# A change to a kernel

A Trainium2 kernel in raw Bass. Each change is traced through the code before it is run; then its result is given, and at the end why.

## The inputs

From the reference program:

~~~python
D_MODEL = 1024
BATCH = 1
SEQ = 256
DEPTH = 1
DEC_BATCH = 8
DEC_SEQ = 4
PAST_LEN = 2048
PAGE_SIZE = 128
N_META = 16
EPS = 1e-6
NEG_INF = -1e30
A_HEADS = 8
A_KV_HEADS = 2
A_HEAD_DIM = 64
A_GROUP = A_HEADS // A_KV_HEADS
WINDOW = 128
ATTN_BLOCK = 128
ROPE_THETA = 500000.0
ROPE_DIM = A_HEAD_DIM // 4
META_PAD = ATTN_BLOCK - N_META
B_HEADS = 4
B_KEY_DIM = 64
B_VAL_DIM = 128
GATE_RANK = 16
GATE_NORMALIZER = 16.0
GLA_CHUNK = 64
PEER_HEADS = 8
PEER_KEYS = 128
PEER_EXPERTS = PEER_KEYS * PEER_KEYS
PEER_QDIM = 128
PEER_HALF = PEER_QDIM // 2
PEER_TOPK = 16
PEER_BLOCK = 256
A_Q_WIDTH = A_HEADS * A_HEAD_DIM
A_KV_WIDTH = A_KV_HEADS * A_HEAD_DIM
B_QK_WIDTH = B_HEADS * B_KEY_DIM
B_V_WIDTH = B_HEADS * B_VAL_DIM
PROJ_SIZES = (A_Q_WIDTH, A_KV_WIDTH, A_KV_WIDTH, B_QK_WIDTH, B_QK_WIDTH, B_V_WIDTH, B_V_WIDTH, GATE_RANK, D_MODEL, D_MODEL)
PROJ_COLS = sum(PROJ_SIZES)
kernel_name = 'hybrid_swa_gla_peer_step'
_drawn_inputs = setup_inputs
def setup_inputs(seed: int = 0) -> dict:
    key = jax.random.key(seed)
    ks = jax.random.split(key, 21)
    def nrm(k, shape, scale):
        return jax.random.normal(k, shape, jnp.float32) * scale
    return {
        'x_prompt': nrm(ks[0], (BATCH, SEQ, D_MODEL), 1.0),
        'x_sample': nrm(ks[1], (DEC_BATCH, DEC_SEQ, D_MODEL), 1.0),
        'cache_k_window': nrm(ks[2], (DEPTH, DEC_BATCH, WINDOW, A_KV_HEADS, A_HEAD_DIM), 1.0),
        'cache_v_window': nrm(ks[3], (DEPTH, DEC_BATCH, WINDOW, A_KV_HEADS, A_HEAD_DIM), 1.0),
        'state_gla': nrm(ks[4], (DEPTH, DEC_BATCH, B_HEADS, B_KEY_DIM, B_VAL_DIM), 0.5),
        'meta_tokens': nrm(ks[5], (N_META, D_MODEL), 1.0),
        'g_norm_mix': 1.0 + nrm(ks[6], (DEPTH, D_MODEL), 0.05),
        'w_in': nrm(ks[7], (DEPTH, D_MODEL, PROJ_COLS), D_MODEL ** -0.5),
        'w_gate_up': nrm(ks[8], (DEPTH, GATE_RANK, B_QK_WIDTH), GATE_RANK ** -0.5),
        'b_gate': nrm(ks[9], (DEPTH, B_QK_WIDTH), 0.1),
        'attn_sinks': nrm(ks[10], (DEPTH, A_HEADS), 0.5),
        'g_gla_norm': 1.0 + nrm(ks[11], (DEPTH, B_VAL_DIM), 0.05),
        'w_branch_a': nrm(ks[12], (DEPTH, A_Q_WIDTH, D_MODEL), A_Q_WIDTH ** -0.5),
        'w_branch_b': nrm(ks[13], (DEPTH, B_V_WIDTH, D_MODEL), B_V_WIDTH ** -0.5),
        'w_out': nrm(ks[14], (DEPTH, D_MODEL, D_MODEL), D_MODEL ** -0.5),
        'g_norm_ffn': 1.0 + nrm(ks[15], (DEPTH, D_MODEL), 0.05),
        'w_peer_q': nrm(ks[16], (DEPTH, D_MODEL, PEER_HEADS * PEER_QDIM), D_MODEL ** -0.5),
        'peer_sub_keys': nrm(ks[17], (DEPTH, PEER_HEADS, 2, PEER_KEYS, PEER_HALF), PEER_HALF ** -0.5),
        'peer_u': nrm(ks[18], (DEPTH, PEER_EXPERTS, D_MODEL), D_MODEL ** -0.5),
        'peer_v': nrm(ks[19], (DEPTH, PEER_EXPERTS, D_MODEL), PEER_HEADS ** -0.5),
        'g_norm_final': 1.0 + nrm(ks[20], (D_MODEL,), 0.05),
    }
def setup_inputs(seed=0):
    import zlib
    import numpy as np
    out = dict(_drawn_inputs(seed))
    spreads = {}
    factors = {'attn_sinks': 8.0}
    for name, (base, spread) in spreads.items():
        noise = np.random.default_rng([zlib.crc32(name.encode()), seed]).standard_normal(out[name].shape)
        drawn = base * np.exp(spread * noise) if base else spread * noise
        out[name] = __import__('jax').numpy.asarray(drawn.astype(out[name].dtype))
    for name, factor in factors.items():
        out[name] = (out[name] * factor).astype(out[name].dtype)
    return out
~~~

## The kernel

This version passes the check below. Parts that the changes do not touch are left out, as marked.

~~~python
from contextlib import ExitStack
import numpy as np
import concourse.bass as bass
from concourse import mybir
F32 = mybir.dt.float32
F32R = mybir.dt.float32r
I32 = mybir.dt.int32
U32 = mybir.dt.uint32
ALU = mybir.AluOpType
ACT = mybir.ActivationFunctionType
AX_X = mybir.AxisListType.X
P = 128
D = 1024
KT = D // P
SEQ, META, DEC_B, DEC_T = 256, 16, 8, 4
SAMP = DEC_B * DEC_T
PAST, META_PAD, WINDOW = 2048, 112, 128
AH, AKV, AD = 8, 2, 64
AG = AH // AKV
ROPE = AD // 4
THETA = 500000.0
BH, BK, BV = 4, 64, 128
# ... lines 23 to 30 left out
A, B, C = 0, 1, 2
COL = (0, 128, 256)
ROWS = (128, 128, SAMP + META)
OUTS = (128, 128, SAMP)
NT = 304
NO = 288
TILES = (A, B, C)
ORDER = (C, A, B)
Q0, K0, QB0, KB0, VB0, GB0, LR0, GA0, GR0 = 0, 512, 768, 1024, 1280, 1792, 2304, 2320, 3344
CST = dict(ident=128, cos=3 * ROPE, sin=3 * ROPE // 2, mask_a=176, mask_b=256, mask_s=320, gla=128, gla_s=SAMP,
           reset=NT, hsel=AH, batch=DEC_B * SAMP, batch_rows=DEC_B, iota=TOPK, rowsel=8, gcol=16, slots=4 * 32,
           quad=128)
CST_AT, _n = {}, 0
for _name, _w in CST.items():
# ... lines 45 to 51 stand in the diff
    inv = np.float32(THETA) ** (-np.arange(0, ROPE, 2, dtype=np.float32) / np.float32(ROPE))
    r = np.arange(P)
    pos = np.stack([META + r, META + 128 + r, np.where(r < SAMP, PAST + r % DEC_T, r - SAMP)], 1)
    ang = pos.astype(np.float32)[:, :, None] * inv.astype(np.float32)
    cos, sin = np.cos(ang).astype(np.float32), np.sin(ang).astype(np.float32)
    c["cos"][:] = np.concatenate([cos, cos], 2).reshape(P, -1)
    c["sin"][:] = sin.reshape(P, -1)
    q = r[:, None]
    key = np.arange(176)[None]
    own = key <= q
    meta = (key >= 160) & (q <= META_PAD + key - 160)
    c["mask_a"][:] = np.where(np.where(key < 128, own, meta), 0.0, NEG)
    key = np.arange(256)[None]
    c["mask_b"][:] = np.where(np.where(key < 128, key >= q, key - 128 <= q), 0.0, NEG)
    step = q % DEC_T
    for grp in range(2):
        key = np.arange(160)[None]
        new = (key - 128) // DEC_T == grp * 4 + q // 32
        new = new & ((key - 128) % DEC_T <= step)
        c["mask_s"][:, grp * 160:grp * 160 + 160] = np.where(np.where(key < 128, key >= step, new), 0.0, NEG)
    i = np.arange(P)[None]
    c["gla"][:] = (q <= i) & (q // CHUNK == i // CHUNK)
    i = np.arange(SAMP)[None]
# ... lines 75 to 77 left out
    b, i = np.arange(DEC_B)[:, None], np.arange(SAMP)[None]
    c["batch"][:] = (i // DEC_T == b).reshape(1, -1)
    c["batch_rows"][:] = q // DEC_T == np.arange(DEC_B)[None]
    c["iota"][:] = np.arange(TOPK)
    c["hsel"][:] = q // DEC_T % AH == np.arange(AH)[None]
    c["rowsel"][:] = q % 8 == np.arange(8)[None]
    c["gcol"][:] = q // 8 == np.arange(16)[None]
# ... lines 85 to 92 stand in the diff
    jobs += [("hT2.0", "v"), ("hT2.1", "v"), ("kv1", "a"), ("kv2", "a"), ("lrT", "v")]
    jobs += [(f"qc{j}", "a") for j in range(AG)]
    jobs += [(f"q{t}", "a") for t in TILES]
    jobs += [(f"vbT{h}", "a") for h in range(BH)] + [("ld0", "v"), ("ld1", "v")]
    jobs += [(f"kT{t}", "v") for t in TILES] + [(f"qT{t}", "a") for t in TILES]
    jobs += [(f"gb{h}", "v") for h in range(BH)] + [(f"vb{t}", "a") for t in TILES]
    jobs += [("kb0", "v"), ("kb1", "v"), ("qb0", "v"), ("qb1", "v")]
# ... lines 100 to 110 left out
    for m in range(KT):
# ... lines 112 to 115 left out
    jobs += [(f"wo{n}.{A}", "v") for n in range(2)] + [("list0", "v")] + [(f"wo{n}.{B}", "v") for n in range(2)]
    jobs += [(f"h2T{A}.{half}", "a") for half in range(2)] + [("pq1", "a"), ("ps1", "a")]
    jobs += [(f"h2T{B}.{half}", "a") for half in range(2)]
    return jobs
JOBS = psum_jobs()
AT = {name: i for i, (name, _) in enumerate(JOBS)}
DRAINS = {"v": [n for n, e in JOBS if e == "v"], "a": [n for n, e in JOBS if e == "a"]}
ORDINAL = {n: i + 1 for e in "va" for i, n in enumerate(DRAINS[e])}
DRAINER = dict(JOBS)
RING = 3
# ... lines 126 to 128 left out
UNIT_AT = {n: i for i, (n, _) in enumerate(UNITS)}
NS = 8
GROUPS = 32
N_UNITS = 9
TILE_OF = (C, A, A, A, A, B, B, B, B)
NQ = N_UNITS * GROUPS
SUM_BANK = {C: 4, A: 6, B: 4}
# ... lines 136 to 146 left out
WORK_ORDINAL = {n: i + 1 for e in "va" for i, n in enumerate(WORK_DRAINS[e])}
def hybrid_step(nc, x_prompt, x_sample, cache_k, cache_v, state_gla, meta_tokens, g_mix, w_in, w_gate_up, b_gate,
                sinks, g_gla, w_a, w_b, w_out, g_ffn, w_pq, sub_keys, peer_uv, g_final, cst_in,
                y_prompt, y_sample, nk_prompt, nv_prompt, ns_prompt, nk_sample, nv_sample, ns_sample):
    with ExitStack() as ctx:
        def row_bytes(shape):
            return -(-4 * int(np.prod(shape[1:])) // 32) * 32
        def place(at, *tensors):
            found = []
            for name, shape, *dt in tensors:
                found.append(nc.alloc_sbuf_tensor_at(name, shape, *(dt or [F32]), offset=at))
                at += row_bytes(shape)
            assert at <= SB_END, (tensors[-1], at)
            return found, at
        def sem(name):
            return ctx.enter_context(nc.semaphore(name))
        ps = ctx.enter_context(nc.psum_tensor("ps", [P, 8, 512], F32))
        (cst, x, hT, gvec, gT, gffn, stat, xqc, gq, gfq, cstat, fst, keys), at = place(
            SB_BASE, ("cst", [P, CST_COLS]), ("x", [P, 2, D]), ("hT", [P, KT, NT]), ("gvec", [19, P]), ("gT", [P, 19]),
            ("gffn", [P, D]), ("stat", [P, 4, 4]), ("xqc", [P, 256]), ("gq", [P, 256]), ("gfq", [P, 256]),
            ("cstat", [P, 4]), ("fst", [P, 3, 4, 4]), ("keys", [P, PH, P]))
        ring_at = at
        (ring, mT, yaT, ybT), room_at = place(at, ("ring", [P, RING, 4096]), ("mT", [P, KT, NT]),
                                              ("yaT", [P, AG, NT]), ("ybT", [P, BH, NT]))
        mt_at = ring_at + 4 * RING * 4096
        (qkv, qT, kz, kTs, kcT, vc, sinkb, sinkr, sinkt, soft, softs, qs, qzs, pss, pz, pnT, ya, vb, gate, wgu,
         lrT, eb, bcum, kt, ket, qh, atm, ats, ke, s0, oss), at = place(
            room_at, ("qkv", [P, 3, 768]), ("qT", [P, AG, NT]), ("kz", [P, AKV, NT]), ("kTs", [P, SAMP]),
            ("kcT", [P, DEC_B, P]), ("vc", [P, DEC_B, P]), ("sinkb", [P, AH]), ("sinkr", [P, 1]),
            ("sinkt", [P, AH]), ("soft", [P, 6, AH]), ("softs", [P, 6, 2]), ("qs", [P, 2, P]),
            ("qzs", [P, DEC_B, P]), ("pss", [P, 2, 160]), ("pz", [P, 2, 4 * P]), ("pnT", [SAMP, 2, P]),
            ("ya", [P, 512]), ("vb", [P, 3, 512]), ("gate", [P, BH, NO]),
            ("wgu", [RANK, 256]), ("lrT", [RANK, NT]), ("eb", [P, 2, NT]), ("bcum", [P, 2, NT]),
            ("kt", [P, 2, NT]), ("ket", [P, 2, NT]), ("qh", [P, BH, NT]), ("atm", [P, 2, BH, P]),
            ("ats", [SAMP, BH, SAMP]), ("ke", [P, 3, 2, P]), ("s0", [P, 2, DEC_B, BV]), ("oss", [P, 3, 4, BH]))
        (kc,), _ = place(at, ("kc", [P, DEC_B, P]))
        (st,), at = place(at, ("st", [P, 5, 2, BV]))
        (hrow, xc), _ = place(at, ("hrow", [P, 3, D]), ("xc", [P, D]))
        (ropet, so, sm, pT), _ = place(at, ("ropet", [P, 10, 2 * ROPE]), ("so", [P, 2, P]), ("sm", [P, AH, 256]),
                                       ("pT", [P, AH, 2, P]))
        (qsz, vblk, yb, sga), _ = place(at, ("qsz", [P, BH, DEC_B, SAMP]), ("vblk", [SAMP, DEC_B, BV]),
# ... lines 188 to 217 stand in the diff
            return cst[:, at:at + w]
        ident = C_("ident")
        x_in = [sem(f"x_in{t}") for t in TILES]
        ident_landed, cst_landed = sem("ident_landed"), sem("cst_landed")
        gains_landed = sem("gains_landed")
# ... lines 223 to 230 stand in the diff
        uv_landed = [sem(f"uv_landed{s}") for s in range(NS)]
        filled = sem("bank_filled")
        drained = {"v": sem("bank_drained_v"), "a": sem("bank_drained_a")}
        v_step = sem("v_step")
        a_step = sem("a_step")
        zeroed = sem("zeroed")
        ssq_done, mean_done, root_done, rows_normed = (sem(k) for k in ("ssq_done", "mean_done", "root_done",
                                                                        "rows_normed"))
        roped = sem("roped")
        ld_abs, ld_log, b_ready, b_exp, last_ready, ket_exp = (sem(k) for k in ("ld_abs", "ld_log", "b_ready",
                                                                                "b_exp", "last_ready", "ket_exp"))
        gate_sig, first_gate_ready = sem("gate_sig"), sem("first_gate_ready")
        max_ready, probs_ready = sem("max_ready"), sem("probs_ready")
        qs_ready, smax_ready, sprobs_ready = sem("qs_ready"), sem("smax_ready"), sem("sprobs_ready")
        states_ready = sem("states_ready")
        o_squared, o_mean, o_root = sem("o_squared"), sem("o_mean"), sem("o_root")
# ... lines 247 to 256 stand in the diff
        work_filled = sem("work_filled")
        work_drained = {"v": sem("work_drained_v"), "a": sem("work_drained_a")}
        spread, dotted, gelu_done, factored, wz_ready, combined = (sem(k) for k in (
            "spread", "dotted", "gelu_done", "factored", "wz_ready", "combined"))
        xq_ready, acc_read = sem("xq_ready"), sem("acc_read")
        pool_turn = sem("pool_turn")
        fin_ssq, fin_mean, fin_root, y_ready = (sem(k) for k in ("fin_ssq", "fin_mean", "fin_root", "y_ready"))
# ... lines 264 to 287 left out
        def unit_dmas(unit):
            full = slot(unit, KT)
# ... lines 290 to 292 left out
            if unit in ("q", "vb", "gb", "qkb", "ga0", "ga1"):
                at = dict(q=Q0, vb=VB0, gb=GB0, qkb=QB0, ga0=GA0, ga1=GA0 + 512)[unit]
                return [(full, w_in_v[:, :, at:at + 512])]
            n = int(unit[-1])
            if unit.startswith("mix"):
                wav = w_a[0].rearrange("(g j d) n -> g d j n", g=AKV, j=AG)
                cols = slice(256 * n, 256 * n + 256)
# ... lines 300 to 305 left out
        for name, _ in UNITS:
            total[UNIT_AT[name] % RING] += 16 * len(unit_dmas(name))
            landed_at[name] = total[UNIT_AT[name] % RING]
        def unit_ready(eng, unit):
            if unit == "wq1":
                return eng.wait_ge(wq1_landed, 16)
# ... lines 312 to 314 left out
        def _(sp):
            for dst, src in ((gvec[0:8, :], g_mix[0].rearrange("(k p) -> k p", p=P)),
                             (gvec[8:16, :], g_ffn[0].rearrange("(k p) -> k p", p=P)),
                             (gvec[16:18, :], b_gate[0].rearrange("(k p) -> k p", p=P)), (gvec[18:19, :], g_gla)):
                sp.dma_start(dst, src).then_inc(gains_landed, 16)
            sp.dma_start(x[:, A, :], x_prompt[0, 0:128, :]).then_inc(x_in[A], 16)
            sp.dma_start(x[:, B, :], x_prompt[0, 128:256, :]).then_inc(x_in[B], 16)
            sp.dma_start(xc[0:SAMP, :], x_sample.rearrange("b t d -> (b t) d")).then_inc(x_in[C], 16)
            sp.dma_start(xc[SAMP:SAMP + META, :], meta_tokens).then_inc(x_in[C], 16)
            for n, (unit, _) in enumerate(UNITS):
                if n >= RING:
                    sp.wait_ge(filled, AT[UNITS[n - RING][1]] + 1)
                for dst, src in unit_dmas(unit):
                    sp.dma_start(dst, src).then_inc(unit_landed[n % RING], 16)
                if unit == "ga0":
                    sp.wait_ge(roped, 3)
                    need(sp, "kv0", "kv1", "kv2")
                    for c0, prompt, sample in ((512, nk_prompt, nk_sample), (640, nv_prompt, nv_sample)):
                        sp.dma_start(prompt[0, 0].rearrange("s g d -> s (g d)"),
                                     qkv[:, B, c0:c0 + P]).then_inc(mixer_out, 16)
                        sp.dma_start(sample[0, :, WINDOW - DEC_T:WINDOW].rearrange("b t g d -> b t (g d)"),
                                     qkv[0:SAMP, C, c0:c0 + P]).then_inc(mixer_out, 16)
                if unit == "gb":
                    for c in range(4):
                        cols, lanes = slice(256 * c, 256 * c + 256), slice(32 * c, 32 * c + 32)
                        sp.dma_start(xqc[lanes, :], x_sample.rearrange("b t d -> (b t) d")[:, cols]
                                     ).then_inc(quarters_landed, 16)
                        sp.dma_start(gq[lanes, :], g_ffn[0:1, cols].broadcast_to([32, 256])
                                     ).then_inc(quarters_landed, 16)
                        sp.dma_start(gfq[lanes, :], g_final.rearrange("(o d) -> o d", o=1)[:, cols].broadcast_to([32, 256])
                                     ).then_inc(quarters_landed, 16)
                    sp.dma_start(keys[:, :, :].rearrange("n h (c d) -> n h c d", c=2),
                                 sub_keys[0].rearrange("h c n d -> n h c d")).then_inc(keys_landed, 16)
                if unit == "wo1":
                    sp.wait_ge(states_ready, 4 * 5)
                    for p in range(2):
                        sp.dma_start(ns_prompt[0, 0, 2 * p:2 * p + 2].rearrange("h d e -> (h d) e"),
                                     st[:, 4, p, :]).then_inc(mixer_out, 16)
                    need(sp, "us3.1")
                    for p in range(2):
                        sp.dma_start(ns_sample[0, :, 2 * p:2 * p + 2].rearrange("b h d e -> (h d) b e"),
# ... lines 356 to 364 stand in the diff
                    cols, lanes = slice(256 * c, 256 * c + 256), slice(32 * c, 32 * c + 32)
                    if t == C:
                        dst = y_sample.rearrange("b t d -> (b t) d")[:, cols].rearrange("(q r) e -> r q e", q=1)
                    else:
                        dst = y_prompt[0, 128 * t:128 * t + 128, cols].rearrange("(q r) e -> r q e", q=4)
                    sp.dma_start(dst, xq[t][lanes]).then_inc(y_out[i], 16)
            for i in range(3):
                sp.wait_ge(y_out[i], 16 * 4)
            sp.wait_ge(cache_copied, 16 * 2)
        @block.gpsimd
        def _(pool):
            pool.dma_start(cst[:, 0:P], cst_in[:, 0:P]).then_inc(ident_landed, 16)
            unit_ready(pool, "q")
            pool.dma_start(cst[:, P:CST_COLS], cst_in[:, P:CST_COLS]).then_inc(cst_landed, 16)
            for dst, src in ((wgu[:, :], w_gate_up[0]),
                             (sinkb[:, :], sinks[0:1, :].broadcast_to([P, AH])),
                             (gffn[:, :], g_ffn[0:1, :].broadcast_to([P, D]))):
# ... lines 382 to 387 left out
            for cache, out in ((cache_k, nk_sample), (cache_v, nv_sample)):
                pool.dma_start(out[0, :, 0:WINDOW - DEC_T].rearrange("b s g d -> b (s g d)"),
                               cache[0, :, DEC_T:WINDOW].rearrange("b s g d -> b (s g d)")
                               ).then_inc(cache_copied, 16)
            for buf in (kz, qh, qs, qzs, pz, atm, ats):
                pool.memset(buf[:], 0.0).then_inc(zeroed, 1)
# ... lines 394 to 406 stand in the diff
                    pool.wait_ge(listed, u + 1)
                if q >= NS:
                    pool.wait_ge(combined, q - NS + 1)
                pool.sem_inc(pool_turn, 1)
                at = q % GROUPS
# ... lines 412 to 428 stand in the diff
        def _(pe):
            def open_(job):
                assert AT[job] == pe_at[0], (job, JOBS[pe_at[0]])
                pe_at[0] += 1
                if AT[job] >= 8:
                    need(pe, JOBS[AT[job] - 8][0])
# ... lines 435 to 442 left out
            def rows_of(unit, job, t, c0, n):
                bank, r, w = open_(job), ROWS[t], slot(unit, KT)
                for k in range(KT):
                    ins = pe.matmul(bank[0:r, 0:n], hT[:, k, COL[t]:COL[t] + r], w[:, k, c0:c0 + n],
                                    start=(k == 0), stop=(k == KT - 1))
                close(ins)
            def cols_of(unit, job, c0, n, width):
                bank, w = open_(job), slot(unit, KT)
                for k in range(KT):
                    ins = pe.matmul(bank[0:n, 0:width], w[:, k, c0:c0 + n], hT[:, k, 0:width],
                                    start=(k == 0), stop=(k == KT - 1))
                close(ins)
            def turn_normed(t):
                pe.wait_ge(rows_normed, t + 1)
                r = ROWS[t]
                for half in range(2):
                    bank = open_(f"hT{t}.{half}").rearrange("p (k r) -> p k r", k=4)
                    for k in range(4):
                        c0 = (4 * half + k) * P
                        ins = pe.transpose(bank[:, k, 0:r], hrow[0:r, t, c0:c0 + P], ident[0:r, 0:r])
                    close(ins)
            turn_normed(A)
            turn_normed(B)
            for t in TILES:
# ... lines 467 to 469 left out
                if t == A:
                    turn_normed(C)
# ... lines 472 to 612 left out
            for t in (A, B):
# ... lines 614 to 616 left out
                for h in range(BH):
                    cols = slice(h * BV, h * BV + BV)
# ... lines 619 to 627 left out
            for h in range(BH):
                cols = slice(h * BV, h * BV + BV)
# ... lines 630 to 664 left out
            pe.wait_ge(merged, KT)
# ... lines 666 to 683 left out
            pe.wait_ge(keys_landed, 16)
# ... lines 685 to 690 left out
            pe.wait_ge(c_ssq, 1)
            close(pe.matmul(bank[:, 0:1], C_("quad"), cstat[:, 0:1], start=True, stop=True))
            bank = open_("hTC")
            pe.wait_ge(c_normed, 1)
# ... lines 695 to 707 left out
            for b in range(2):
                for c in range(4):
                    ins = pe.matmul(bank[32 * c:32 * c + 32, 256 * b:256 * b + 256], qpc[:, b, 32 * c:32 * c + 32],
                                    kbd[:, 2 * c + b, :], start=True, stop=True)
            close(ins)
            def spread_lists(bank, n):
                pe.wait_ge(routed, n + 1)
                for k in range(4):
                    ins = pe.matmul(bank[:, 16 * k:16 * k + 16], lists[:, k].rearrange("p i k -> p (i k)"), C_("gcol"),
                                    start=True, stop=True)
                return ins
            def turn_rows(i, t):
                pe.wait_ge(rows_normed, 3 + i)
                for half in range(2):
                    bank = open_(f"h2T{t}.{half}").rearrange("p (k r) -> p k r", k=4)
                    for k in range(4):
                        c0 = (4 * half + k) * P
                        ins = pe.transpose(bank[:, k, :], h2[:, t, c0:c0 + P], ident)
                    close(ins)
            def head_queries(bank, n):
                t, h0 = TILE_OF[n], 2 * ((n - 1) % 4)
                unit, w = f"wq{h0 // 4}", slot(f"wq{h0 // 4}", KT)
                unit_ready(pe, unit)
                need(pe, f"h2T{t}.1")
                for hh in range(2):
                    c0 = (h0 + hh) % 4 * P
                    for k in range(KT):
                        ins = pe.matmul(bank[:, hh * P:hh * P + P], w[:, k, c0:c0 + P], hT[:, k, COL[t]:COL[t] + P],
                                        start=(k == 0), stop=(k == KT - 1))
                return ins
            def head_scores(bank, n):
                h0 = 2 * ((n - 1) % 4)
                for hh in range(2):
                    ins = pe.matmul(bank[:, hh * 256:hh * 256 + 256], qp[:, n % 2, hh, :], kbd[:, h0 + hh, :],
                                    start=True, stop=True)
                return ins
            for n in range(2):
                out_rows(A, n)
            close(spread_lists(open_("list0"), 0))
            for n in range(2):
                out_rows(B, n)
            turn_rows(1, A)
            close(head_queries(open_("pq1"), 1))
            bank = open_("ps1")
            need(pe, "pq1")
# ... lines 753 to 763 stand in the diff
                    pe.wait_ge(dotted, q - 1)
# ... lines 765 to 772 stand in the diff
                t = TILE_OF[u]
                part = 0 if t == C else g // 4
                opens = q % GROUPS < 16 and TILE_OF.index(t) == u and g % (16 if t == C else 8) == 0
                if q == 32:
                    work_need(pe, "pq3")
                    work_need(pe, "list2")
# ... lines 779 to 782 left out
                pe.wait_ge(uv_landed[s], 16 * (q // NS + 1))
                bank, c0 = SUM_BANK[t] + part // 2, part % 2 * 256
                for c in range(4):
                    ins = pe.matmul(ps[32 * c:32 * c + 32, bank, c0:c0 + 256], wz[s][:, :],
                                    uv[s][:, D + 256 * c:D + 256 * c + 256],
# ... lines 788 to 821 left out
        def _(act):
# ... lines 823 to 829 left out
            def squares(t):
                act.wait_ge(x_in[t], 32 if t == C else 16)
# ... lines 832 to 834 left out
                act.activation(spare[0:r], xrow[t][0:r, :].rearrange("p (a b) -> p a b", a=4), ACT.Square,
                               accum_out=stat[0:r, t, 0:1]).then_inc(ssq_done, 1)
# ... lines 837 to 848 left out
            for j in range(AG):
                copy(qT[:, j, :], drains(f"qc{j}")[:, 0:NT], f"qc{j}")
# ... lines 851 to 854 left out
            for h in range(BH):
                copy(vbT[:, h, :], drains(f"vbT{h}")[:, 0:NT], f"vbT{h}")
# ... lines 857 to 875 left out
            def probs(i, width):
                act.wait_ge(max_ready, i + 1)
                for h in range(AH):
                    act.activation(sm[:, h, 0:width], sm[:, h, 0:width], ACT.Exp, bias=soft[:, 1, h:h + 1],
                                   accum_out=soft[:, 3, h:h + 1])
# ... lines 881 to 883 left out
            def turn(t):
# ... lines 885 to 892 left out
                keep_gate(1 if t == A else 3)
# ... lines 894 to 903 left out
            for grp in range(2):
                act.activation(pss[:, grp, :], pss[:, grp, :], ACT.Exp, bias=softs[:, 1, grp:grp + 1],
                               accum_out=softs[:, 3, grp:grp + 1])
            act.activation(softs[:, 4, :], softs[:, 2, :], ACT.Exp).then_inc(sprobs_ready, 1)
            turn(A)
            probs(1, 256)
            keep_gate(2)
            turn(B)
# ... lines 912 to 915 left out
            for t in TILES:
                r, bank = OUTS[t], take(act, f"o{t}")
                if t:
                    act.wait_ge(o_squared, t)
                for h in range(BH):
                    ins = act.activation(ket[0:r, h // 2, h % 2 * BV:h % 2 * BV + BV],
                                         bank[0:r, h * BV:h * BV + BV], ACT.Square, accum_out=oss[0:r, t, 0, h:h + 1])
# ... lines 923 to 928 left out
            need(act, "ga7")
            act.activation(mT[:, :, 0:NO], mT[:, :, 0:NO], ACT.Sigmoid).then_inc(first_gate_ready, 1)
            for mt in range(KT):
                job = f"gr{mt}"
                bank = drains(job)
                if mt >= 2:
# ... lines 935 to 947 stand in the diff
            def list_exp(n):
                act.wait_ge(fv_ready, n + 1)
# ... lines 950 to 957 stand in the diff
            def keep_turned(t):
                for half in range(2):
# ... lines 960 to 965 stand in the diff
            copy(qp[:, 1].rearrange("p h r -> p (h r)"), drains("pq1")[:, 0:256], "pq1")
            copy(sc[:, 1].rearrange("r h n -> r (h n)"), drains("ps1"), "ps1")
            row_squares(2, B)
            keep_turned(B)
            def weigh(q):
                u, g, s = q // GROUPS, q % 16, q % NS
                at = q % GROUPS
                act.wait_ge(dotted, q + 1)
                if q >= NS:
                    act.wait_ge(combined, q - NS + 1)
                act.activation(acts[:, 0, s:s + 1], dots[:, s:s + 1], ACT.Gelu).then_inc(gelu_done, 1)
                act.wait_ge(gelu_done, q + 1)
                if at == 0:
                    act.wait_ge(weights_listed, u + 1)
                act.activation(acts[:, 1, s:s + 1], acts[:, 0, s:s + 1], ACT.Copy, scale=wT[:, u, at:at + 1]
                               ).then_inc(factored, 1)
                act.wait_ge(factored, q + 1)
                act.activation(wz[s][:, :], C_("slots")[:, 32 * (g % 4):32 * (g % 4) + 32], ACT.Copy,
                               scale=acts[:, 1, s:s + 1]).then_inc(wz_ready, 1)
            def keep_work(job):
                bank, n = work_take(act, job), int(job[-1])
                if job.startswith("pq"):
                    out = qp[:, n % 2].rearrange("p h r -> p (h r)")
                    work_release(act.activation(out, bank[:, 0:256], ACT.Copy), job)
                else:
                    act.wait_ge(routed, n - 1)
                    out = sc[:, n % 2].rearrange("r h n -> r (h n)")
                    work_release(act.activation(out, bank, ACT.Copy), job)
            def quarter_rows(t, part):
                if part == 0:
                    act.wait_ge(h2_split, 2 + t)
                for c in range(4):
                    ins = act.activation(xq[t][32 * c:32 * c + 32, part, :],
                                         x[32 * part:32 * part + 32, t, 256 * c:256 * c + 256], ACT.Copy)
                if part == 3:
                    ins.then_inc(xq_ready, 1)
            def final_squares(i):
                t = ORDER[i]
                act.wait_ge(acc_read, i + 1)
                for part in range(QUARTERS[t]):
                    ins = act.activation(junk[:, part, :], xq[t][:, part, :], ACT.Square,
                                         accum_out=fst[:, t, 0, part:part + 1])
# ... lines 1008 to 1028 left out
        def _(dve):
# ... lines 1030 to 1060 left out
            def rope(t):
# ... lines 1062 to 1066 left out
                half = ROPE // 2
# ... lines 1068 to 1074 left out
                dve.tensor_tensor(heads[:, :, half:ROPE], ropet[0:r, :, half:ROPE],
                                  ropet[0:r, :, ROPE + half:2 * ROPE], ALU.add).then_inc(roped, 1)
# ... lines 1077 to 1099 left out
            dve.wait_ge(zeroed, 7)
# ... lines 1101 to 1120 left out
            for p in range(2):
                job = f"qb{p}"
                bank = drains(job)
                for hh in range(2):
                    lanes = slice(hh * BK, hh * BK + BK)
# ... lines 1126 to 1128 left out
            def row_max(t):
# ... lines 1130 to 1141 left out
                dve.tensor_tensor(soft[:, 2, :], sinkb[:, :], soft[:, 0, :], ALU.subtract).then_inc(max_ready, 1)
# ... lines 1143 to 1153 left out
            for g in range(AKV):
                lanes = slice(g * AD, g * AD + AD)
# ... lines 1156 to 1196 left out
            for grp in range(2):
                job = f"soT{grp}"
                bank = drains(job)
                for g in range(AKV):
                    lanes = slice(g * AD, g * AD + AD)
# ... lines 1202 to 1214 left out
            for n in range(5):
# ... lines 1216 to 1219 left out
                for p in range(2):
                    for hh in range(2):
                        lanes = slice(hh * BK, hh * BK + BK)
# ... lines 1223 to 1239 left out
            for t in TILES:
# ... lines 1241 to 1247 left out
                rows = yb[0:r, t, :].rearrange("r (h e) -> r h e", h=BH)
                release(dve.tensor_tensor(rows, bank[0:r, :].rearrange("r (h e) -> r h e", h=BH),
                                          oss[0:r, t, 3, :].unsqueeze(2).broadcast_to([r, BH, BV]), ALU.mult), job)
            for t in TILES:
                job, cols = f"ybT{t}", slice(COL[t], COL[t] + OUTS[t])
# ... lines 1253 to 1258 left out
            for mt in range(KT):
# ... lines 1260 to 1275 left out
                if mt < BH:
                    lanes = slice((mt % 2) * BK, (mt % 2) * BK + BK)
                    for i in range(2):
                        job = f"us{mt}.{i}"
                        bank = drains(job).rearrange("p (b e) -> p b e", b=4)
                        part = s0[lanes, mt // 2, 4 * i:4 * i + 4, :]
# ... lines 1282 to 1284 left out
            dve.wait_ge(quarters_landed, 16 * 12)
# ... lines 1286 to 1288 left out
            dve.wait_ge(zeroed, 8)
# ... lines 1290 to 1299 left out
            dve.wait_ge(c_ssq, 1)
# ... lines 1301 to 1303 left out
            dve.engine_nop().then_inc(c_mean, 1)
            dve.wait_ge(c_root, 1)
            link(dve.reciprocal(cstat[:, 3:4], cstat[:, 2:3]))
            dve.scalar_tensor_tensor(out=h2q[:, :], in0=xqc[:, :], scalar=cstat[:, 3:4], in1=gq[:, :], op0=ALU.mult,
                                     op1=ALU.mult).then_inc(c_normed, 1)
# ... lines 1309 to 1311 left out
            def add_out(i, t, n):
                job = f"wo{n}.{t}"
                bank = drains(job)
                part = x[:, t, 512 * n:512 * n + 512]
# ... lines 1316 to 1362 left out
            def numbers(w, stage):
# ... lines 1364 to 1375 left out
                elif stage == 3:
                    number = sif[:, :, :].unsqueeze(2).broadcast_to([P, 2, TOPK, TOPK])
                    ins = dve.tensor_tensor(pick[:, :, :, :], pick[:, :, :, :], number, ALU.mult)
                elif stage == 4:
                    ins = dve.tensor_reduce(eij[:, :, :].rearrange("r c k -> r (c k)"), grid, AX_X, ALU.add)
                else:
                    ins = dve.scalar_tensor_tensor(out=rt[:, w, :], in0=eij[:, 0, :], scalar=float(PK),
                                                   in1=eij[:, 1, :], op0=ALU.mult, op1=ALU.add)
                number_done[0] = mark(ins)
            def weights_begin():
                dve.tensor_tensor(rt[:, 2:4], fv[:, :, :], fv[:, :, 0:1].broadcast_to([P, 2, TOPK]), ALU.subtract
                                  ).then_inc(fv_ready, 1)
            def weights_end(n):
                w = rt[:, 2:4]
                dve.wait_ge(w_exp, n + 1)
                link(dve.tensor_reduce(wsum[:, 0], w, AX_X, ALU.add))
                link(dve.reciprocal(wsum[:, 1], wsum[:, 0]))
                link(dve.tensor_tensor(w, w, wsum[:, 1].unsqueeze(2).broadcast_to([P, 2, TOPK]), ALU.mult))
                value = rt[:, :, :].unsqueeze(2).broadcast_to([P, 4, 8, TOPK])
                mine = C_("rowsel").unsqueeze(1).unsqueeze(3).broadcast_to([P, 4, 8, TOPK])
                dve.tensor_tensor(lists[:, :, :, :], value, mine, ALU.mult).then_inc(routed, 1)
# ... lines 1397 to 1410 left out
            def take_list(n, bank):
                dve.tensor_copy(idx[:, n, :], bank[:, 0:32]).then_inc(listed, 1)
                return dve.tensor_copy(wT[:, n, :], bank[:, 32:64])
            need(dve, "psC")
            for step in range(5):
                route_step(0, step)
            add_out(1, A, 0)
# ... lines 1418 to 1424 stand in the diff
            ins = take_list(0, bank)
            release(ins, "list0")
            need(dve, "list0")
            dve.engine_nop().then_inc(weights_listed, 1)
            norm_rows(1, A)
            add_out(2, B, 0)
            add_out(2, B, 1)
            row_mean(2, B)
            norm_rows(2, B)
            def dot(q):
                s = q % NS
                dve.wait_ge(spread, q + 1)
                dve.wait_ge(uv_landed[s], 16 * (q // NS + 1))
                rows = ps[:, 2 * (q % 2):2 * (q % 2) + 2, :]
                u = uv[s][:, 0:D].rearrange("p (a b) -> p a b", a=2)
                dve.tensor_tensor_reduce(u, rows, u, 1.0, 0.0, ALU.mult, ALU.add, dots[:, s:s + 1]).then_inc(dotted, 1)
            def add_sums(i):
                t = ORDER[i]
                dve.wait_ge(combined, (GROUPS, 5 * GROUPS, NQ)[i])
# ... lines 1444 to 1446 left out
                if t == C:
                    out, sums = xqc[:, :], ps[:, SUM_BANK[t], 0:256]
                else:
                    out, sums = h2[:, t, :].rearrange("p (a b) -> p a b", a=2), ps[:, SUM_BANK[t]:SUM_BANK[t] + 2, :]
                dve.tensor_tensor(out, out, sums, ALU.add).then_inc(acc_read, 1)
            def final_mean(i):
                t = ORDER[i]
                bank = work_take(dve, f"fq{i}")
                ins = dve.tensor_scalar(fst[:, t, 1, 0:QUARTERS[t]], bank[:, 0:QUARTERS[t]], 1.0 / D, EPS, ALU.mult,
# ... lines 1456 to 1459 left out
            def final_rows(i):
                t = ORDER[i]
                n = QUARTERS[t]
                dve.wait_ge(fin_root, i + 1)
                link(dve.reciprocal(fst[:, t, 3, 0:n], fst[:, t, 2, 0:n]))
                for part in range(n):
                    ins = dve.scalar_tensor_tensor(out=xq[t][:, part, :], in0=xq[t][:, part, :],
# ... lines 1467 to 1474 stand in the diff
                        if n == 1:
                            need(dve, "ps1")
                        else:
                            work_need(dve, f"ps{n}")
                    route_step(n, q % 16)
                if q >= 17 and q % 16 == 1 and q // 16 < N_UNITS:
# ... lines 1481 to 1498 left out
_OUTS = [(1, SEQ, D), (DEC_B, DEC_T, D), (1, 1, WINDOW, AKV, AD), (1, 1, WINDOW, AKV, AD), (1, 1, BH, BK, BV),
         (1, DEC_B, WINDOW, AKV, AD), (1, DEC_B, WINDOW, AKV, AD), (1, DEC_B, BH, BK, BV)]
def kernel(**inputs):
    import concourse.bacc as bacc
    from concourse.bass_utils import run_bass_kernel_spmd
    nc = bacc.Bacc("TRN2", target_bir_lowering=False, num_devices=1)
    arrays, args = {}, []
    inputs["peer_uv"] = np.concatenate([inputs["peer_u"][0], inputs["peer_v"][0]], 1)
    for name in _INS:
        a = np.ascontiguousarray(inputs[name])
# ... lines 1509 to 1515 stand in the diff
    r = run_bass_kernel_spmd(nc, [arrays], core_ids=[0])
    return tuple(r.results[0][f"out_{i}"] for i in range(len(_OUTS)))
~~~

## The check

Each version is built for the chip and then run in the instruction-level simulator with its race detector on. The run must end, and the outputs must be finite and agree with the reference within bounds. A version can fail by a data race, a semaphore race, a deadlock, NaN or inf, wrong values, a read of memory that it has not written, or a refusal by the build. The simulator fills memory that was never written with NaN and refuses most reads of bytes that still belong to an earlier tile. The race detector takes semaphore waits and drains, with what follows from them, as order. Queue order serves between TensorE's matmuls and transposes, except in the row-tile case below; on another engine it does not order a compute instruction's write after an earlier compute instruction's read, whatever the distance. It also counts as data races, when nothing orders them, two engines on one PSUM bank and 32-partition quadrant, reads included; two matmuls from different row tiles of one tiling mode into one bank and quadrant; and two Pool instructions in which different Q7 cores both read or both write the same 16 partitions, the cores being counted from each operand's start partition. A wait on an engine's compute instruction covers its earlier compute instructions. Most reads of SBUF or PSUM bytes last written under another tensor's name are refused, padding included.

## Change 1, to the kernel above

~~~diff
--- before.py
+++ after.py
@@ -45,7 +45,7 @@
     CST_AT[_name] = (_n, _w)
     _n += _w
 CST_COLS = _n
-E4_COLS = 4 * P
+E8_COLS = 8 * P
 def shape_constants():
     c = {k: np.zeros((P, w), np.float32) for k, w in CST.items()}
     c["ident"][:] = np.eye(P)
@@ -85,8 +85,9 @@
     v, col = np.arange(4)[:, None], np.arange(32)[None]
     c["slots"][:] = (8 * v + q[:, :, None] // 16 == col).reshape(P, -1)
     c["quad"][:] = q % 32 == np.arange(P)[None] % 32
-    e4 = (q[:, :, None] % 32 == 8 * v + np.arange(P)[None] // 16).reshape(P, -1).astype(np.float32)
-    return np.concatenate([c[k] for k in CST] + [e4], 1)
+    half = 8 * np.arange(8)[:, None] + np.arange(P)[None] // 16
+    e8 = (q[:, :, None] % 64 == half).reshape(P, -1).astype(np.float32)
+    return np.concatenate([c[k] for k in CST] + [e8], 1)
 def psum_jobs():
     jobs = [("gvecT", "v")]
     jobs += [(f"hT{t}.{half}", "v") for t in (A, B) for half in range(2)] + [("kv0", "a")]
@@ -188,30 +189,28 @@
                                         ("yb", [P, 3, 512]), ("sga", [P, 2, NT]))
         vbT = sm[:, 0:5, :].rearrange("p h k -> p (h k)")[:, 0:BH * NT].rearrange("p (h n) -> p h n", h=BH)
         xrow = (x[:, 0, :], x[:, 1, :], xc[:, :])
-        (h2hic, h2loc), _ = place(mt_at + row_bytes([P, KT, NT]), ("h2hic", [SAMP, D], F32R), ("h2loc", [SAMP, D], F32R))
+        (hlc, hiq, loq, qpc, pqc, h2q), _ = place(mt_at + row_bytes([P, KT, NT]), ("hlc", [P, D], F32R), ("hiq", [P, 256], F32R),
+                                   ("loq", [P, 256], F32R), ("qpc", [P, 2, P]), ("pqc", [P, 256]), ("h2q", [P, 256]))
         (uv0, uv1, uv2, uv3, uv4, wq1, h2, kbd), at = place(
             room_at, *((f"uv{s}", [P, 2 * D]) for s in range(5)), ("wq1", [P, KT, 512]), ("h2", [P, 2, D]),
             ("kbd", [P, PH, 2 * PK]))
-        (qp, qpc, pqc, htc, h2q, sc, less, sv, si, sif, cand, cand2, fv, fpos, fij, fijf, pick, eij, rt, wsum,
-         lists, idx, wT, e4, dots, acts, junk, *wz), at = place(
-            at, ("qp", [P, 2, 2, P]), ("qpc", [P, 2, P]), ("pqc", [P, 256]), ("htc", [P, KT, SAMP]), ("h2q", [P, 256]),
+        (qp, htc, sc, less, sv, si, sif, cand, cand2, fv, fpos, fij, fijf, pick, eij, rt, wsum,
+         lists, idx, wT, e8, dots, acts, junk, *wz), at = place(
+            at, ("qp", [P, 2, 2, P]), ("htc", [P, KT, SAMP]),
             ("sc", [P, 2, 2, 2 * PK]), ("less", [P, 2, 2, PK]), ("sv", [P, 2, 2, TOPK]), ("si", [P, 2, 2, TOPK], U32),
             ("sif", [P, 2, TOPK]), ("cand", [P, 2, TOPK * TOPK]), ("cand2", [P, 2, TOPK * TOPK]),
             ("fv", [P, 2, TOPK]), ("fpos", [P, 2, TOPK], U32), ("fij", [P, 2, TOPK], U32), ("fijf", [P, 2, TOPK]),
             ("pick", [P, 2, TOPK, TOPK]), ("eij", [P, 2, TOPK]), ("rt", [P, 4, TOPK]), ("wsum", [P, 2, 2]),
             ("lists", [P, 4, 8, TOPK]), ("idx", [P, N_UNITS, GROUPS], I32), ("wT", [P, N_UNITS, GROUPS]),
-            ("e4", [P, 4, P], F32R), ("dots", [P, NS]), ("acts", [P, 2, NS]), ("junk", [P, 4, 256]),
+            ("e8", [P, 8, P], F32R), ("dots", [P, NS]), ("acts", [P, 2, NS]), ("junk", [P, 4, 256]),
             *((f"wz{s}", [P, 32]) for s in range(NS)))
-        e4raw = lists[:, :, :, :].rearrange("p s i k -> p (s i k)")
+        e8raw = junk[:, :, :].rearrange("p a b -> p (a b)")
         (uv5,), _ = place(mt_at, ("uv5", [P, 2 * D]))
         (uv6, uv7), _ = place(ring_at, ("uv6", [P, 2 * D]), ("uv7", [P, 2 * D]))
-        (h2hi, h2lo), _ = place(ring_at + 2 * 4 * 4096, ("h2hi", [P, 2, D], F32R), ("h2lo", [P, 2, D], F32R))
+        (hl,), _ = place(ring_at + 2 * 4 * 4096, ("hl", [P, 2, 2, D], F32R))
         uv = (uv0, uv1, uv2, uv3, uv4, uv5, uv6, uv7)
-        h2nat = h2[0:SAMP, 1, :]
         xq = (h2[:, 0, :].rearrange("p (q e) -> p q e", q=4), h2[:, 1, :].rearrange("p (q e) -> p q e", q=4),
               xqc[:, :].rearrange("p (q e) -> p q e", q=1))
-        high = (h2hi[:, 0, :], h2hi[:, 1, :], h2hic[:, :])
-        low = (h2lo[:, 0, :], h2lo[:, 1, :], h2loc[:, :])
         QUARTERS = (4, 4, 1)
         def C_(name):
             at, w = CST_AT[name]
@@ -223,8 +222,8 @@
         small_landed = sem("small_landed")
         cache_landed = sem("cache_landed")
         unit_landed = [sem(f"unit_landed{s}") for s in range(RING)]
-        quarters_landed, keys_landed, wq1_landed, e4_landed = (sem(k) for k in ("quarters_landed", "keys_landed",
-                                                                               "wq1_landed", "e4_landed"))
+        quarters_landed, keys_landed, wq1_landed, e8_landed = (sem(k) for k in ("quarters_landed", "keys_landed",
+                                                                               "wq1_landed", "e8_landed"))
         mixer_out = sem("mixer_out")
         cache_copied = sem("cache_copied")
         y_out = [sem(f"y_out{i}") for i in range(3)]
@@ -247,10 +246,10 @@
         qsz_ready, vblk_ready, sstate_ready = sem("qsz_ready"), sem("vblk_ready"), sem("sstate_ready")
         merged = sem("merged")
         x2_ready = sem("x2_ready")
-        c_ssq, c_mean, c_root, c_normed, c_moved = (sem(k) for k in ("c_ssq", "c_mean", "c_root", "c_normed",
-                                                                     "c_moved"))
+        c_ssq, c_mean, c_root, c_normed, c_high, c_low = (sem(k) for k in ("c_ssq", "c_mean", "c_root", "c_normed",
+                                                                           "c_high", "c_low"))
         h2_high, h2_split = sem("h2_high"), sem("h2_split")
-        e4_ready = sem("e4_ready")
+        e8_ready = sem("e8_ready")
         kbd_ready = sem("kbd_ready")
         fv_ready, w_exp, routed = sem("fv_ready"), sem("w_exp"), sem("routed")
         listed, weights_listed = sem("listed"), sem("weights_listed")
@@ -356,9 +355,9 @@
                                      s0[:, p]).then_inc(mixer_out, 16)
             sp.wait_ge(mixer_out, 16 * N_MIX_OUT)
             sp.wait_ge(merged, KT)
+            sp.dma_start(e8raw, cst_in[:, CST_COLS:CST_COLS + E8_COLS]).then_inc(e8_landed, 16)
             for dst, src in unit_dmas("wq1"):
                 sp.dma_start(dst, src).then_inc(wq1_landed, 16)
-            sp.dma_start(e4raw, cst_in[:, CST_COLS:CST_COLS + E4_COLS]).then_inc(e4_landed, 16)
             for i, t in enumerate(ORDER):
                 sp.wait_ge(y_ready, i + 1)
                 for c in range(4):
@@ -394,13 +393,14 @@
             pool.wait_ge(mixer_out, 16 * N_MIX_OUT)
             pool.wait_ge(merged, KT)
             pool.memset(kbd[:, :, :], 0.0).then_inc(zeroed, 1)
-            pool.wait_ge(e4_landed, 16)
-            pool.tensor_copy(e4[:, :, :].rearrange("p v m -> p (v m)"), e4raw).then_inc(e4_ready, 1)
-            def split(i, t, rows):
-                r = OUTS[t]
-                pool.tensor_copy(high[t][0:r], rows).then_inc(h2_high, 1)
-                pool.wait_ge(h2_high, i + 1)
-                pool.tensor_tensor(low[t][0:r], rows, high[t][0:r].bitcast(F32), ALU.subtract).then_inc(h2_split, 1)
+            pool.wait_ge(e8_landed, 16)
+            pool.tensor_copy(e8[:, :, :].rearrange("p v m -> p (v m)"), e8raw).then_inc(e8_ready, 1)
+            pool.memset(hlc[:, :].bitcast(F32), 0.0).then_inc(zeroed, 1)
+            def high_rows(t):
+                pool.tensor_copy(hl[0:64, t, 0, :], h2[0:64, t, :]).then_inc(h2_high, 1)
+                pool.wait_ge(h2_high, 2 * t + 1)
+                pool.tensor_copy(hl[64:P, t, 1, :], h2[64:P, t, :]).then_inc(h2_high, 1)
+                pool.wait_ge(h2_high, 2 * t + 2)
             def gather(q):
                 u, s = q // GROUPS, q % NS
                 if q % GROUPS == 0:
@@ -412,17 +412,19 @@
                 pool.indirect_dma_start(uv[s][:, :], None, peer_uv,
                                         bass.IndirectOffsetOnAxis(ap=idx[:, u, at:at + 1], axis=0)
                                         ).then_inc(uv_landed[s], 16)
-            pool.wait_ge(c_moved, 1)
-            split(0, C, h2nat)
+            pool.wait_ge(c_normed, 1)
+            pool.tensor_copy(hiq[:, :], h2q[:, :]).then_inc(c_high, 1)
+            pool.wait_ge(c_high, 1)
+            pool.tensor_tensor(loq[:, :], h2q[:, :], hiq[:, :].bitcast(F32), ALU.subtract).then_inc(c_low, 1)
             for q in range(5):
                 gather(q)
             need(pool, f"wo1.{B}")
             pool.wait_ge(rows_normed, 4)
-            split(1, A, h2[:, 0, :])
+            high_rows(A)
             for q in range(5, NS):
                 gather(q)
             pool.wait_ge(rows_normed, 5)
-            split(2, B, h2[:, 1, :])
+            high_rows(B)
             for q in range(NS, NQ):
                 gather(q)
         @block.tensor
@@ -753,11 +755,10 @@
             close(head_scores(bank, 1))
             turn_rows(2, B)
             need(pe, DRAINS["v"][-1], DRAINS["a"][-1])
-            pe.wait_ge(e4_ready, 1)
+            pe.wait_ge(e8_ready, 1)
             def spread_rows(q):
-                t, g, s = TILE_OF[q // GROUPS], q % 16, q % NS
-                j = 0 if t == C else g // 4
-                lanes = slice(32 * j, 32 * j + 32)
+                t, g = TILE_OF[q // GROUPS], q % 16
+                rows, v = (hlc[:, :], g % 4) if t == C else (hl[:, t, g // 8, :], g % 8)
                 if q % GROUPS == 0 and q // GROUPS in (0, 1, 5):
                     pe.wait_ge(h2_split, ORDER.index(t) + 1)
                 if q >= 2:
@@ -765,8 +766,7 @@
                 for n in range(2):
                     cols = slice(512 * n, 512 * n + 512)
                     out = ps[:, 2 * (q % 2) + n, :]
-                    pe.matmul(out, e4[lanes, g % 4, :], high[t][lanes, cols], start=True, stop=False)
-                    ins = pe.matmul(out, e4[lanes, g % 4, :], low[t][lanes, cols], start=False, stop=True)
+                    ins = pe.matmul(out, e8[:, v, :], rows[:, cols], start=True, stop=True)
                 ins.then_inc(spread, 1)
             def combine(q):
                 u, g, s = q // GROUPS, q % 16, q % NS
@@ -935,13 +935,9 @@
                     act.wait_ge(merged, mt - 1)
                 release(act.activation(sga[:, mt % 2, 0:NO], bank[:, 0:NO], ACT.Sigmoid), job)
             act.wait_ge(x2_ready, 1)
-            act.activation(junk[:, 0, :], xqc[:, :], ACT.Square, accum_out=cstat[:, 0:1]).then_inc(c_ssq, 1)
+            act.activation(h2q[:, :], xqc[:, :], ACT.Square, accum_out=cstat[:, 0:1]).then_inc(c_ssq, 1)
             act.wait_ge(c_mean, 1)
             act.activation(cstat[:, 2:3], cstat[:, 1:2], ACT.Sqrt).then_inc(c_root, 1)
-            act.wait_ge(c_normed, 1)
-            for c in range(4):
-                ins = act.activation(h2nat[:, 256 * c:256 * c + 256], h2q[32 * c:32 * c + 32, :], ACT.Copy)
-            ins.then_inc(c_moved, 1)
             copy(pqc[:, :], drains("pqC")[:, 0:256], "pqC")
             copy(qpc[:, :, :].rearrange("p b r -> p (b r)"), drains("pqTC")[:, 0:256], "pqTC")
             copy(sc[:, 0].rearrange("r h n -> r (h n)"), drains("psC"), "psC")
@@ -950,8 +946,6 @@
                 act.activation(rt[:, 2:4], rt[:, 2:4], ACT.Exp).then_inc(w_exp, 1)
             def row_squares(i, t):
                 act.wait_ge(x2_ready, i + 1)
-                if i == 2:
-                    act.wait_ge(h2_split, 1)
                 act.activation(h2[:, t, :], x[:, t, :], ACT.Square, accum_out=stat[:, t, 0:1]).then_inc(ssq_done, 1)
                 act.wait_ge(mean_done, 3 + i)
                 act.activation(stat[:, t, 2:3], stat[:, t, 1:2], ACT.Sqrt).then_inc(root_done, 1)
@@ -960,6 +954,13 @@
                     job = f"h2T{t}.{half}"
                     bank = drains(job).rearrange("p (k r) -> p k r", k=4)
                     copy(hT[:, 4 * half:4 * half + 4, COL[t]:COL[t] + P], bank, job)
+            act.wait_ge(c_low, 1)
+            act.wait_ge(zeroed, 9)
+            for half, part in enumerate((hiq, loq)):
+                for c in range(4):
+                    ins = act.activation(hlc[64 * half:64 * half + 32, 256 * c:256 * c + 256],
+                                         part[32 * c:32 * c + 32, :].bitcast(F32), ACT.Copy)
+            ins.then_inc(h2_split, 1)
             list_exp(0)
             row_squares(1, A)
             keep_turned(A)
@@ -1418,7 +1419,6 @@
             for step in range(5, 13):
                 route_step(0, step)
             add_out(1, A, 1)
-            dve.wait_ge(e4_ready, 1)
             route_step(0, 13)
             row_mean(1, A)
             bank = drains("list0")
@@ -1467,8 +1467,15 @@
                                                    scalar=fst[:, t, 3, part:part + 1], in1=gfq[:, :], op0=ALU.mult,
                                                    op1=ALU.mult)
                 ins.then_inc(y_ready, 1)
+            def low_rows(t):
+                dve.wait_ge(h2_high, 2 * t + 2)
+                dve.tensor_tensor(hl[64:P, t, 0, :], h2[0:64, t, :], hl[0:64, t, 0, :].bitcast(F32), ALU.subtract)
+                dve.tensor_tensor(hl[0:64, t, 1, :], h2[64:P, t, :], hl[64:P, t, 1, :].bitcast(F32), ALU.subtract
+                                  ).then_inc(h2_split, 1)
             for q in range(NQ):
                 dot(q)
+                if q in (14, 15):
+                    low_rows(q - 14)
                 n = q // 16 + 1
                 if n < N_UNITS and q % 16 < 14:
                     if q % 16 == 0:
@@ -1509,7 +1516,7 @@
         arrays[f"in_{name}"] = a
         args.append(nc.dram_tensor(f"in_{name}", a.shape, mybir.dt.from_np(a.dtype), kind="ExternalInput").ap())
     arrays["shape_constants"] = shape_constants()
-    args.append(nc.dram_tensor("shape_constants", (P, CST_COLS + E4_COLS), F32, kind="ExternalInput").ap())
+    args.append(nc.dram_tensor("shape_constants", (P, CST_COLS + E8_COLS), F32, kind="ExternalInput").ap())
     for i, shape in enumerate(_OUTS):
         args.append(nc.dram_tensor(f"out_{i}", shape, F32, kind="ExternalOutput").ap())
     hybrid_step(nc, *args)
~~~

### Trace

1. Hunks in order.
- `E8_COLS = 8 * P`, and the table `e8` replaces `e4`.
- Placement: `hlc, hiq, loq, qpc, pqc, h2q` go after mT. `qpc`, `pqc` and `h2q` leave the large list, `e8` doubles, `e8raw` moves from `lists` to `junk`, and `hl` replaces `h2hi`/`h2lo`.
- Semaphores: `e8_landed`, `c_high`, `c_low`, `e8_ready`; `c_moved` goes.
- SP: the e8 DMA now precedes wq1.
- Pool: e8 copy, a `hlc` memset (`zeroed` 9), `high_rows`, and the split of `h2q` into `hiq`/`loq`.
- PE: one 128-row matmul per bank instead of two 32-row ones.
- ACT: Square into `h2q`, the h2nat copies removed, eight copies into `hlc`, one `h2_split` wait removed.
- DVE: the `e4_ready` wait removed, `low_rows` at q = 14 and 15.
- Host: the width of `shape_constants`.

2. Table shape. `q[:, :, None] % 64` is (128,1,1) and `half` is (8,128), so the result is (128,8,128), or 1024 columns, equal to E8_COLS. `junk` is 4*256 = 1024 columns. Both sides of the DMA agree.

3. Does the selection pick the right row? For A at g = 11, `hl[:, t, 1, :]` is used with v = 3. Output m takes partitions 24+m//16 and 88+m//16. Partition 88+j of half 1 is the high part of token 88+j. Partition 24+j of half 1 comes from `h2[64:P]` minus high, the low part of token 88+j. The old code took token 32*2+8*3+j = 88+j. For g = 0, half 0 holds high at 0 and low at 64. For g = 15, v = 7 gives tokens 120 to 127. For C, v = g%4 selects rows 0..31 and 64..95, exactly where ACT puts `hiq` and `loq`. The sum is high plus low in one pass, so the values are kept.

4. Space after mT. mT is 8*304*4 = 9728 bytes, and yaT and ybT are 4864 each, so the room before room_at is 19456. The new list ends at 9728 + 4096 + 5*1024 = 18944. It fits, and uv5 ends at 8192, inside mT. The large list gains 2048 and loses 3072, so it shrinks.

5. Are the old users of those bytes finished? `hlc` covers yaT, and the others cover yaT's end and ybT. Pool's memset follows `pool.wait_ge(merged, KT)`. ACT's Square into `h2q` follows `act.wait_ge(x2_ready, 1)`, which the output projection of merged rows feeds. The branch matmuls that read yaT/ybT feed merged, so they are over.

6. Where does `junk` now lie? From room_at: 73728 after kbd, 76800 after htc, 88192 after fijf, 92704 after lists, 95008 after wT, 99104 after e8, and `junk` covers 99200 to 103296. The old layout there is yb (95712 to 101856), sga (101856 to 104288), and parts of pT and xc. SP issues the DMA after `sp.wait_ge(merged, KT)`. ACT reuses sga only on `act.wait_ge(merged, mt - 1)`, so merged marks sga's reads. yb was transposed before the branch products. Nothing live remains.

7. Could another write hit `junk` before Pool copies it? The first Square moved to `h2q`. The printed user left is `final_squares`, which waits `acc_read`; that follows `combined`, and PE reached it past `e8_ready`. The DVE wait that was removed protected `lists`, which no longer carries the raw table.

8. Is hlc wholly written before PE reads it? The memset fills all 128 partitions and raises `zeroed` to 9 (seven, kbd, hlc). ACT waits 9 and `c_low`, then writes rows 0..31 and 64..95, 256 columns a time. The last copy raises `h2_split` and covers the seven before it. DVE's wait for 8 is still met by kbd, since hlc's increment comes later on Pool. The memset writes an F32 view of zeros, and how a builder judges that for an F32R reader is not shown; zero needs no rounding.

9. Pool order. `hiq` is finished under `c_high` before `loq` reads it, both over all partitions. In `high_rows`, operands starting at partition 64 are counted on shifted cores. The wait for 2t+1 stands before that copy and 2t+2 after it, and it covers earlier Pool work. The Trainium skill's GPSIMD page warns that consecutive Pool instructions are no barrier between cores; these waits supply one.

10. Operand rules. The first `low_rows` instruction reads `h2[0:64]` and `hl[0:64]`, both in quadrant 0, and writes 64:128. The second reads both at 64 and writes 0:64. No Vector instruction mixes input quadrants, which is the hang the skill's VectorE page describes. The second reads nothing that the first wrote. ACT moves 32 partitions between starts that are multiples of 32.

11. `h2_split` now has two incrementers. Can DVE meet PE's wait for 1? DVE's first increment is after dot(14), which waits `spread` 15. PE reaches that only after its wait for `h2_split` 1, so ACT comes first. At q = 32 PE wants 2 and at q = 160 it wants 3; both DVE increments are in order on DVE.

12. Can DVE stall at q = 14 or 15? `h2_high` 2 needs wo1.B and `rows_normed` 4, and 4 in `h2_high` needs `rows_normed` 5. `norm_rows(2, B)` is before the dot loop, and Pool runs gathers 5..7 with no `combined` wait, then `high_rows(B)`, then gather(8). No cycle there.

13. `quarter_rows(t, 0)` waits `h2_split` 2+t. For A that value formerly came from Pool before gather(5) and now needs dot(14). Gather(14) needs `combined` 7, hence ACT's weigh(6). A call placed very early in ACT's loop would close a cycle. The calling lines are left out; once dot(14) and dot(15) are behind, the wait is harmless. It also orders the overwrite of h2 after `low_rows` and, through `h2_high`, after Pool's reads.

14. h2nat removal: `row_squares(2, B)` once waited for the split of h2nat. Nothing printed writes h2 rows for C now, so the wait has no subject. `hl` is 16384 bytes, the same footprint in ring slot 2, first written after `need(pool, f"wo1.{B}")`.

15. PE banks. The outputs 2*(q%2)+n are unchanged, and each has start and stop in one matmul. The 32-row tiles are gone, so no row-tile conflict arises. The reuse wait `dotted, q - 1` stays.

16. Weighing: no fault is found in printed lines. The remaining risks are the hidden position of `quarter_rows` (a deadlock) and the F32 memset seen by an F32R matmul (a refusal). The riskiest new access is PE's read of `hlc`, closed by `act.wait_ge(zeroed, 9)` with the `h2_split` increment. The forecast is a pass.

Verdict before the run: it passes the check (chance of passing: 79 in 100).

### Result

The version failed with a data race.

~~~text
RaceCondition: Serialization hazard (Pool instruction with Q7 core 4 reading SBUF partitions 64-79 then Pool instruction with Q7 core 0 reading SBUF partitions 64-79): the earlier instruction completes at semaphore $120 >= 16 and engine Pool has only waited for $120 >= 0 when the current instruction issues; two Q7 cores both reading, or both writing, the same 16 SBUF partitions at the same time can corrupt data and hang the Pool engine (seen on trn2 hardware). Make the Pool engine wait for the earlier instruction's completion before it issues the current one.
Earlier instruction:
I-293 :  PL DMACopy out=[dt.float32@uv0_115_set:[[2048, 128], [1, 2048]]] in=[dt.float32@in_peer_uv_set:[[2048, 16384], [1, 2048]], dt.int32@idx_141_set:[[288, 128], [1, 1]], R[Pool_last_index_291]] queue=qPoolDynamic mode=Copy oob_is_err=True cce_op=AluOpType.bypass single_packet=False ant_dge_precooked=False  update:S[uv_landed0]+=16
Current instruction:
I-314 :  PL TensorCopy wait:S[h2_high]>=1 out=[dt.float32r@hl_158_set+263168:[[4096, 64], [1, 1024]]] in=[dt.float32@h2_121_set+131072:[[2048, 64], [1, 1024]]]  update:S[h2_high]++1
~~~

## Trying a fix

The message pairs two Pool instructions. The earlier, I-293, is the gather into `uv0`; its index operand `idx` starts at partition 0, so core 4 serves 64-79. The current one, I-314, is the second copy of `high_rows(A)`, `pool.tensor_copy(hl[64:P, t, 1, :], h2[64:P, t, :])`. It starts at partition 64, so core 0 serves 64-79. Its wait, `h2_high` >= 1, covers the first copy; Pool has waited for 0 of the 16 on $120, which is the gather's `uv_landed0`. The change brought in the start at 64; the old `split` started at 0. A repair must wait for the gathers in flight or let each core keep its own partitions. The latter needs no DMA wait: copy all 128 partitions into both halves of `hl`. `low_rows` then overwrites the 64 surplus partitions of each half. B uses the same function.

~~~diff
--- before.py
+++ after.py
@@ -398,7 +398,7 @@
             pool.memset(hlc[:, :].bitcast(F32), 0.0).then_inc(zeroed, 1)
             def high_rows(t):
-                pool.tensor_copy(hl[0:64, t, 0, :], h2[0:64, t, :]).then_inc(h2_high, 1)
+                pool.tensor_copy(hl[:, t, 0, :], h2[:, t, :]).then_inc(h2_high, 1)
                 pool.wait_ge(h2_high, 2 * t + 1)
-                pool.tensor_copy(hl[64:P, t, 1, :], h2[64:P, t, :]).then_inc(h2_high, 1)
+                pool.tensor_copy(hl[:, t, 1, :], h2[:, t, :]).then_inc(h2_high, 1)
                 pool.wait_ge(h2_high, 2 * t + 2)
             def gather(q):
~~~

Both copies now start at partition 0, as the gathers' operands do, so no two cores share partitions. The surplus high rows are overwritten by `low_rows` only after `h2_high` 2t+2, which covers both copies, and PE reads only after `h2_split`. Neither DVE instruction reads what the other writes. Counts and space are unchanged. The remaining risk is a fault hidden behind this one, chiefly the left-out position of the `quarter_rows` calls; a pass is more likely. Chance of passing: 86 in 100.

The patched version passed the check.

The run confirms that starting both copies at partition 0 removes the conflict and that `low_rows` may overwrite the surplus rows; the patched version was not run on a chip. The patch cures the fault and adds no order. It gives up no part of the change, only copies 64 surplus partitions in each half. The two `h2_high` waits in `high_rows` stay. The try named a wait for the gathers or unshifted cores as the only repairs; making the second copy on another engine would also remove this pair of Pool instructions, and was not run.

## Why change 1 failed

The deciding rule comes from the statement of the check and from the message: two Pool instructions in which different Q7 cores read the same 16 partitions need a wait or an explicit drain that covers the earlier one's completion, though the tensors differ. Before the change, `split` took operands starting at 0.

A chip would be exposed too: the message cites corruption and Pool hangs on trn2. No chip run of this version is shown.

The trace in hindsight. Step 9 went wrong. It noted "operands starting at partition 64 are counted on shifted cores" and closed with "it covers earlier Pool work" and "these waits supply one". It assumed that a wait on a copy's semaphore also covers the gathers issued earlier. Their completion is a separate DMA increment, `.then_inc(uv_landed[s], 16)`, and no printed Pool line waits on `uv_landed`.

The printed order, gathers 0 to 4 before `high_rows(A)` and 5 to 7 before `high_rows(B)`, gave the pair, and the statement of the check named the rule. Step 12 listed gathers 5..7 and 8, not gather(0), which the message names, and tested them only for deadlock.

Step 5 is loose: `hlc` takes 4096 of yaT's 4864 bytes, and the placement ends 512 bytes before ybT does. Its conclusion is unaffected. Step 6 leaves out `hrow`, whose last 608 bytes also lie under `junk`; its printed reader, the transposes in `turn_normed`, is over by then, so the step's conclusion stands too. The two risks weighed in step 16, the place of `quarter_rows` and the F32 memset of `hlc`, did not fail in the patched version, which keeps both.

To carry over. When a Pool compute operand gains a nonzero start partition, compare its shifted cores with every earlier Pool instruction still in flight, including indirect DMAs reading offsets from SBUF, and look for a wait or an explicit drain that covers each one; a wait on a Pool compute instruction covers the earlier compute instructions, not the gathers.
